# A change to a kernel

A Trainium2 kernel in raw Bass. Each change is traced through the code before it is run; then its result is given, and at the end why.

## The inputs

From the reference program:

~~~python
D_MODEL = 1024
BATCH = 1
SEQ = 256
DEPTH = 2
CHUNK = 64
N_A = DEPTH // 2
N_B = DEPTH - N_A
N_DENSE = (DEPTH + 1) // 2
N_MOE = DEPTH // 2
GMLP_CHUNK = 128
A_FFN = 6 * D_MODEL
A_HALF = A_FFN // 2
A_GROUPS = 8
A_GROUP_DIM = A_HALF // A_GROUPS
B_HEAD_DIM = 64
B_HEADS = D_MODEL // B_HEAD_DIM
Q_BLOCK = 128
D_FF = ((8 * D_MODEL // 3 + 255) // 256) * 256
N_EXPERTS = 8
TOP_K = 2
D_EXPERT = 7 * D_MODEL // 2
RMS_EPS = 1e-6
NEG_INF = -1e30
HEAD_DIM = 64
ROT_DIM = HEAD_DIM // 4
ROPE_THETA = 500000.0
DIL_GROUPS = ((128, 1), (512, 4), (2048, 16))
HEADS_PER_DIL_GROUP = 2
N_HEADS_A = len(DIL_GROUPS) * HEADS_PER_DIL_GROUP
N_HEADS_B = 6
N_HEADS_M = 4
MOBA_BLOCK = 256
MOBA_TOPK = 3
MOBA_Q_CHUNK = 32
N_MEM = 256
D_FF_2 = 4 * D_MODEL
N_BRANCH = 3
WIDTH_A = N_HEADS_A * HEAD_DIM
WIDTH_A_OUT = HEADS_PER_DIL_GROUP * HEAD_DIM
WIDTH_B = N_HEADS_B * HEAD_DIM
WIDTH_M = N_HEADS_M * HEAD_DIM
D_IN = 3 * WIDTH_A + 3 * WIDTH_B + WIDTH_M + N_BRANCH * D_MODEL
def setup_inputs(seed=0):
    out = dict(first_inputs(seed))
    for name, value in second_inputs(seed + 1).items():
        if name != "x":
            out[name + "_2"] = value
    return out
def setup_inputs(seed=0):
    import zlib
    import numpy as np
    out = dict(_drawn_inputs(seed))
    spreads = {}
    factors = {'a_v_norm_g': 3.173,
     'kv_norm_g': 8.0,
     'kv_b_f': 3.658,
     'k_norm_g': 3.925,
     'b_norm_g': 4.478,
     'q_norm_g': 8.0,
     'norm_mix_2': 3.945,
     'norm_mem_2': 8.0}
    for name, (base, spread) in spreads.items():
        noise = np.random.default_rng([zlib.crc32(name.encode()), seed]).standard_normal(out[name].shape)
        drawn = base * np.exp(spread * noise) if base else spread * noise
        out[name] = jnp.asarray(drawn.astype(out[name].dtype))
    for name, factor in factors.items():
        out[name] = (out[name] * factor).astype(out[name].dtype)
    return out
~~~

## The kernel

This version passes the check below. Parts that the changes do not touch are left out, as marked.

~~~python
from contextlib import ExitStack
import concourse.bass as bass
from concourse import mybir
F32 = mybir.dt.float32
F32R = mybir.dt.float32r
BF16 = mybir.dt.bfloat16
I32 = mybir.dt.int32
U32 = mybir.dt.uint32
ALU = mybir.AluOpType
ACT = mybir.ActivationFunctionType
AX = mybir.AxisListType
P = 128
S = 256
NT = S // P
D = 1024
KC = D // P
BANK = 512
EPS = 1e-6
DEPTH = 2
HD = 64
# ... lines 21 to 26 left out
HEADS = D // HD
N_EXP = 8
# ... lines 29 to 33 left out
W_A, W_B, W_M = 384, 384, 256
# ... lines 35 to 44 left out
C_ID, C_TRI, C_IOTA, C_ONES, C_COS = 0, 128, 256, 384, 640
# ... lines 46 to 50 left out
G_K, G_Q, G_BF, G_L = 48, 49, 50, 51
N_SML = G_L + DEPTH * 3 * KC
GATES = [0, 1, 4, 5, 2, 3]
QKVG = [("kv", 0), ("kv", 1), ("bi", 0), ("bi", 1), ("kv", 2), ("kv", 3), ("bi", 2), ("bi", 3)]
# ... lines 55 to 99 left out
T_NUM, T_BANK, T_PREV = {}, {}, {}
def number_fills():
    last = [None, None]
    for where, keys in (("first", T_FIRST), ("layer", T_LAYER)):
        if where == "layer":
            last = [None, None]
        for n, k in enumerate(keys):
            bank = k[-1] % 2
# ... lines 108 to 126 left out
def expert_units():
    keys = []
# ... lines 129 to 147 left out
def items_layer():
    out = []
    for t in range(NT):
        a = []
        for hh in range(H_A):
            tiles = []
            for g, (diag, off) in enumerate(((CAUSAL, NEAR), (D4, D4OFF), (D16, D16OFF))):
                head = 2 * g + hh
# ... lines 156 to 158 left out
             for h in range(H_B)]
        m = [(H_A + h, [(12 + h, 6 + h // 2, kt, ("m", h), None, None) for kt in range(NT)])
             for h in range(H_M)]
        if t == 0:
            out += [(t, a), (t, b)]
        else:
            out += [(t, a[0:1]), (t, a[1:2]), (t, b[0:3]), (t, b[3:6])]
# ... lines 166 to 173 stand in the diff
            w_layer, out):
    ctx = ExitStack()
    with ctx:
        def sb(name, shape, dt=F32):
            return ctx.enter_context(nc.sbuf_tensor(name, shape, dt))
        def sem(name):
            return ctx.enter_context(nc.semaphore(name))
        raw = sb("raw", [P, RING, UNIT])
# ... lines 182 to 185 left out
        x_hi = sb("x_hi", [P, KC, S], F32R)
        x_lo = sb("x_lo", [P, KC, S], F32R)
        t_hi = sb("t_hi", [P, KC, S], F32R)
        t_lo = sb("t_lo", [P, KC, S], F32R)
        gu = sb("gu", [P, NT, BANK])
        pr = sb("pr", [P, NT, BANK])
        arena = sb("arena", [P, 6 * NT * D])
        qz = sb("qz", [P, HEADS, S])
        kT = sb("kT", [P, KC, S])
        cst = sb("cst", [P, N_CST])
# ... lines 196 to 204 stand in the diff
        rs = sb("rs", [P, 2 * HEADS])
        rsn = sb("rsn", [P, len(LATE), NT])
        ssv = sb("ssv", [P, NT, NA])
        nmx = sb("nmx", [P, 2, 8])
        sums = sb("sums", [P, NT, HEADS])
        rsum = sb("rsum", [P, NT, HEADS])
        npass_i = sb("npass_i", [P, 1], I32)
        ident = cst[:, C_ID:C_ID + P]
# ... lines 213 to 215 left out
        ones = cst[:, C_ONES:C_ONES + P]
        ones2 = cst[:, C_ONES:C_ONES + S]
        mask_f = gu[:, :, :].rearrange("p t n -> p (t n)")[:, 0:N_MASK * P]
        def slab(n, width=NT * D, at=0):
            return arena[:, n * NT * D + at:n * NT * D + at + width]
        v_a = slab(0, NT * A_HALF).rearrange("p (t n) -> p t n", t=NT)
        gv_b = slab(3, A_HALF)
        wsT = slab(4, A_GROUPS * P, at=D).rearrange("p (g i) -> p g i", g=A_GROUPS)
        ws = slab(5, A_GROUPS * P).rearrange("p (g j) -> p g j", g=A_GROUPS)
        wsr = slab(5).rearrange("p (t g i) -> p t g i", t=NT, g=A_GROUPS)
        k_t = slab(0).rearrange("p (t n) -> p t n", t=NT)
        v_t = slab(1).rearrange("p (t n) -> p t n", t=NT)
# ... lines 228 to 238 stand in the diff
        dispg = slab(0, NT * SLOTS, at=D + 256).rearrange("p (t n) -> p t n", t=NT)
        comb = slab(0, S, at=D + 512)
        ye = slab(1, D)
        lg = slab(1, NT * 8, at=D).rearrange("p (t n) -> p t n", t=NT)
        mx8 = slab(1, NT * 8, at=D + 16).rearrange("p (t n) -> p t n", t=NT)
        mi8 = slab(1, NT * 8, at=D + 32).bitcast(U32).rearrange("p (t n) -> p t n", t=NT)
        mif = slab(1, NT * 8, at=D + 48).rearrange("p (t n) -> p t n", t=NT)
# ... lines 246 to 259 left out
        Y = ctx.enter_context(nc.psum_tensor("Y", [P, 4, BANK], F32))
        U = ctx.enter_context(nc.psum_tensor("U", [P, 2, BANK], F32))
        T = ctx.enter_context(nc.psum_tensor("T", [P, 2, BANK], F32))
# ... lines 263 to 266 left out
        def pair(n):
            return [U[:, t, :] for t in range(NT)] if n % 2 == 0 else [Y[:, t, :] for t in range(NT)]
        side = [Y[:, NT + t, :] for t in range(NT)]
# ... lines 270 to 279 left out
        s_rest = sem("s_rest")
# ... lines 281 to 284 left out
        s_wf = sem("s_wf")
        s_wr = sem("s_wr")
# ... lines 287 to 289 left out
        s_zero = sem("s_zero")
# ... lines 291 to 295 left out
        t_filled = sem("t_filled")
        t_split = sem("t_split")
        t_done = sem("t_done")
# ... lines 299 to 303 left out
        proj_out = sem("proj_out")
        hid_act = sem("hid_act")
        hid_ready = sem("hid_ready")
        v_ready = sem("v_ready")
        sp_v = sem("sp_v")
        sp_a = sem("sp_a")
        h_done = sem("h_done")
        v_step = sem("v_step")
        f_diag = sem("f_diag")
# ... lines 313 to 318 stand in the diff
        p_turned = sem("p_turned")
        pT_a = sem("pT_a")
        pT_v = sem("pT_v")
        pv_done = sem("pv_done")
        gate_tile0 = sem("gate_tile0")
        bi_tile0 = sem("bi_tile0")
        o0_turned = sem("o0_turned")
# ... lines 326 to 330 left out
        r_wr = sem("r_wr")
# ... lines 332 to 361 left out
        def filled(key, l=None):
            n = T_NUM[key] + 1
            return n if l is None else l * N_TL + n
# ... lines 365 to 367 left out
        def proj(key, l=None):
            n = PROJ[key] + 1
            return n if l is None else l * N_PL + n
# ... lines 371 to 376 left out
        def xr_no(key, l=None):
            n = XRS[key] + 1
            return n if l is None else l * 2 + n
        def rs_no(key, l=None):
            n = LATE[key] + 1
            return n if l is None else l * 3 + n
        def h_no(stage, t, l=None):
            n = H_STAGE[stage] * NT + t + 1
            return n if l is None else l * (2 * NT) + n
# ... lines 386 to 391 stand in the diff
            return rsn[:, LATE[key], t:t + 1]
        def sums_no(key, l=None):
            n = ["ad", "fd", "bo", "wo", "md"].index(key) + 1
            return n if l is None else l * 2 + n
        def item_no(i, l=None):
            return i + 1 if l is None else l * N_I2 + N_I1 + i + 1
        def pj_no(br, t, l):
# ... lines 399 to 409 left out
        def _(sp):
            sp.dma_start(ident, cst_d[:, C_ID:C_ID + P]).then_inc(s_const, 16)
            sp.dma_start(h[:, 0, :], x[0, 0:P, :]).then_inc(s_x[0], 16)
            sp.dma_start(sml[:, :], sml_d).then_inc(s_const, 16)
            for u in range(N_FIRST):
                if u == 1:
                    sp.dma_start(h[:, 1, :], x[0, P:S, :]).then_inc(s_x[1], 16)
# ... lines 417 to 442 left out
                sp.wait_ge(xr_ready, xr_no("M") + DEPTH * 2 + t + 1)
                sp.dma_start(out[0, t * P:(t + 1) * P, :], xr[:, t, :]).then_inc(s_out, 16)
            sp.wait_ge(s_out, NT * 16)
        @block.gpsimd
        def _(pool):
            pool.wait_ge(loaded[1], 16)
            pool.dma_start(gv_b, gv_d.partition_broadcast(P)).then_inc(s_gv, 16)
# ... lines 450 to 457 stand in the diff
            pool.wait_ge(o_done, o_no(1, DEPTH - 1))
            pool.dma_start(gfin, gfin_d.partition_broadcast(P)).then_inc(s_gfin, 16)
        @block.scalar
        def _(act):
            at = [0]
            def hi(u, l=None):
                s = unit_slot(u)
                n = LANDED[u]
                act.wait_ge(loaded[s], n if l is None else l * (N_LAYER // RING * 16) + n)
                if u >= RING:
                    n = u + 1 - RING
                    act.wait_ge(unit_used, n if l is None else l * N_LAYER + n)
                act.activation(w_hi[:, s, :], raw[:, s, :], ACT.Copy).then_inc(hi_ready, 1)
            def ahead(key, l=None):
                end = N_FIRST if l is None else N_FIRST + N_LAYER
                while at[0] < min(UNITS[key] + AHEAD + 1, end):
                    hi(at[0], l)
                    at[0] += 1
# ... lines 476 to 480 left out
            def split_rows(name, dest, gain, l=None, groups=4, start=0):
                for g in range(start, groups):
                    act.wait_ge(t_filled, filled((name, g), l))
# ... lines 484 to 487 left out
                    else:
                        for i in range(4):
                            last = act.activation(dest[:, k0 + i, tok], T[:, b, i * P:(i + 1) * P], ACT.Copy,
                                                  scale=gain[:, k0 + i:k0 + i + 1])
# ... lines 492 to 500 left out
            def evac(key, dest, func, banks, norm, l=None):
# ... lines 502 to 505 left out
                last.then_inc(proj_out, 1)
# ... lines 507 to 529 left out
            def split_hidden(key, chunks, l=None):
                buf = key[1] % 2
                for b in range(chunks // 2):
                    k = (*key, b) if chunks == 4 else key
                    act.wait_ge(t_filled, filled(k, l))
                    d = t_hi[:, 4 * buf + 2 * b:4 * buf + 2 * b + 2, :]
                    act.activation(d.rearrange("p k n -> p (k n)"), T[:, T_BANK[k], :], ACT.Copy).then_inc(t_split, 1)
            def split_o0(dest, chunks, l=None):
                act.wait_ge(o0_turned, 1 if l is None else l + 2)
                for g in range(2):
                    k = slice(4 * g, min(4 * g + 4, chunks))
                    n = k.stop - k.start
                    act.activation(dest[:, k, 0:P], Y[:, g, 0:n * P].rearrange("p (k n) -> p k n", k=n),
                                   ACT.Copy).then_inc(o0_hi, 1)
            def softmax(items, beside, l=None):
                beside(-1)
                for i in range(-1, len(items)):
# ... lines 547 to 554 left out
                    act.wait_ge(mx_ready, item_no(i + 1, l))
# ... lines 556 to 562 left out
            def pT_copy(i, l):
                act.wait_ge(p_turned, item_no(i, l))
                act.activation(pT_sb[:, 0:BANK], U[:, 0, :], ACT.Copy).then_inc(pT_a, 1)
# ... lines 566 to 577 left out
            def spatial():
                for j in range(1, NT * A_GROUPS, 2):
                    t, g = j // A_GROUPS, j % A_GROUPS
                    act.wait_ge(t_filled, filled(("sp", j)))
                    act.activation(v_a[:, t, g * A_GD:(g + 1) * A_GD], T[:, T_BANK["sp", j], 0:A_GD], ACT.Identity,
                                   bias=sml[:, G_BT + g:G_BT + g + 1]).then_inc(sp_a, 1)
# ... lines 584 to 589 left out
            root("KV", NT)
            def evac_part(key, banks):
                name, c = key
                dest = {"kv": (k_t, v_t), "bi": (q_t, gate_t)}[name][c // 2]
                evac(key, lambda t: dest[:, t, c % 2 * BANK:(c % 2 + 1) * BANK],
                     ACT.Sigmoid if name == "bi" and c >= 2 else ACT.Copy, banks, "KV")
            evac_part(QKVG[0], pair(0))
            split_rows("nB", t_hi, gains(G_B), groups=2)
# ... lines 598 to 618 stand in the diff
                                   scale=late("KV", 0)).then_inc(gate_tile0, 1)
                if AHEAD1[i + 1]:
                    ahead(AHEAD1[i + 1])
            softmax(ITEMS1, beside1)
            ahead(("bi", 3, 1))
            act.wait_ge(unit_used, used(("bi", 3, 1)))
            act.activation(gate_t[:, 1, BANK:2 * BANK], side[1], ACT.Sigmoid, scale=late("KV", 1)).then_inc(proj_out, 1)
            split_rows("oT", x_hi, None, start=2)
# ... lines 627 to 629 left out
            act.activation(gw[:, :, 1:2], gw[:, :, 0:1], ACT.Exp).then_inc(r_exp, 1)
            act.wait_ge(unit_used, N_FIRST)
            act.sem_inc(e_used, RING)
            def gather_hi(e, b, n):
                act.wait_ge(e_gath, n)
                act.activation(x_hi[:, 4 * b:4 * b + 4, tokens(e)], Y[:, 3 - b, :].rearrange("p (k n) -> p k n", k=4),
                               ACT.Copy).then_inc(e_ghi, 1)
# ... lines 637 to 641 left out
            with act.Fori(0, npass) as ps:
# ... lines 643 to 647 left out
                def e_hi_next():
# ... lines 649 to 652 left out
                    act.activation(w_hi[:, s, :], e_raw(k), ACT.Copy).then_inc(e_hi, 1)
# ... lines 654 to 663 left out
                for g in range(N_STEP):
# ... lines 665 to 677 left out
                    act.activation(t_hi[:, 4 * (g % 2):4 * (g % 2) + 4, 0:SLOTS],
                                   T[:, g % 2, :].rearrange("p (k n) -> p k n", k=4), ACT.Copy).then_inc(e_thi, 1)
# ... lines 680 to 687 left out
            for l in range(DEPTH):
# ... lines 689 to 709 left out
                def ahead_gate(b):
                    key, hf = gate_unit(b)
# ... lines 712 to 738 left out
        def _(dve):
            at = [0]
            steps = [0]
            def order(ins):
                steps[0] += 1
                ins.then_inc(v_step, 1)
                dve.wait_ge(v_step, steps[0])
# ... lines 746 to 749 left out
            def ahead(key, l=None):
                end = N_FIRST if l is None else N_FIRST + N_LAYER
                while at[0] < min(UNITS[key] + AHEAD + 1, end):
                    lo(at[0], l)
                    at[0] += 1
# ... lines 755 to 797 left out
            def gated(key, other, l=None):
                if key != ("au", 0):
                    ahead((*key, 1), l)
                if key[1] > 0:
                    before = (key[0], key[1] - 1)
# ... lines 803 to 822 left out
            def split_hidden(key, chunks, l=None):
                buf = key[1] % 2
                for b in range(chunks // 2):
# ... lines 826 to 828 left out
                    dve.tensor_tensor(t_lo[:, sl, :].rearrange("p k n -> p (k n)"), T[:, T_BANK[k], :],
                                      t_hi[:, sl, :].rearrange("p k n -> p (k n)").bitcast(F32),
                                      ALU.subtract).then_inc(t_done, 1)
# ... lines 832 to 848 left out
            def softmax(items, beside, finish, l=None):
                for i in range(-1, len(items)):
                    if i >= 0:
                        n = sum(len(o[1]) for o in items[i][1]) * P
                        dve.wait_ge(p_turned, item_no(i, l))
                        dve.tensor_copy(pT_sb[:, BANK:n], U[:, 1, 0:n - BANK]).then_inc(pT_v, 1)
                    if i + 1 < len(items):
                        outs = items[i + 1][1]
                        w = len(outs[0][1]) * P
                        dve.wait_ge(l_filled, item_no(i + 1, l))
# ... lines 859 to 864 left out
                    if i >= 0 and (i + 1 == len(items) or items[i + 1][0] != items[i][0]):
                        dve.wait_ge(pv_done, item_no(i, l))
# ... lines 867 to 883 left out
            for c in range(NA):
                ahead(("av", c, 1))
                if c == 3:
                    for i in range(2):
                        dve.wait_ge(t_filled, filled(("wsT", i)))
                        dve.tensor_copy(wsT[:, 4 * i:4 * i + 4, :].rearrange("p g n -> p (g n)"),
                                        T[:, T_BANK["wsT", i], :]).then_inc(t_done, 1)
                    dve.wait_ge(t_done, filled(("wsT", 1)))
                    dve.memset(wsT[HD:P, :, 0:HD], 0.0)
                dve.wait_ge(proj_out, proj(("av", c)))
# ... lines 894 to 904 left out
            dve.tensor_copy(identb[:, :], ident).then_inc(s_bf, 1)
            dve.tensor_copy(maskb[:, :, :].rearrange("p m n -> p (m n)"), mask_f).then_inc(s_bf, 1)
            dve.wait_ge(s_bf, 2)
            dve.wait_ge(s_rest, 16)
            order(dve.tensor_reduce(ss[:, :], ssv[:, :, :], AX.X, ALU.add))
            dve.tensor_scalar(var[:, 0:NT], ss[:, :], 1.0 / A_HALF, EPS, ALU.mult, ALU.add).then_inc(n_var, 1)
            inverse(NT, "V")
            for t in range(NT):
                dve.tensor_scalar(wsr[:, t, :, :].rearrange("p g i -> p (g i)"), wsT[:, :, :].rearrange("p g i -> p (g i)"),
                                  rs[:, t:t + 1], None, ALU.mult).then_inc(v_ready, 1)
            ahead(("au", 0, 1))
            for j in range(0, NT * A_GROUPS, 2):
                t, g = j // A_GROUPS, j % A_GROUPS
                dve.wait_ge(t_filled, filled(("sp", j)))
                dve.tensor_scalar(v_a[:, t, g * A_GD:(g + 1) * A_GD], T[:, T_BANK["sp", j], 0:A_GD],
                                  sml[:, G_BT + g:G_BT + g + 1], None, ALU.add).then_inc(sp_v, 1)
            dve.wait_ge(sp_v, A_GROUPS * NT // 2)
            dve.wait_ge(sp_a, A_GROUPS * NT // 2)
            dve.sem_inc(t_done, NT * A_GROUPS)
# ... lines 924 to 926 left out
            row_scale(h, "F")
            dve.wait_ge(rs_ready, rs_no("F"))
            mlp("fu", "fd", NF, 2, 1, None)
            add_and_split(("fd", NF - 2), ("fd", NF - 1), ("kv", 0, 0), "nKV", gains(G_KV))
            after_h("F")
            row_scale(h, "KV")
            dve.wait_ge(rs_ready, rs_no("KV"))
# ... lines 934 to 944 stand in the diff
                    last = dve.tensor_reduce(var[:, t * HEADS:(t + 1) * HEADS],
                                             sq_t[:, t, :].rearrange("p (o d) -> p o d", d=HD), AX.X, ALU.add)
                order(last)
                dve.tensor_scalar(var[:, :], var[:, :], 1.0 / HD, EPS, ALU.mult, ALU.add).then_inc(n_var, 1)
                ahead(after)
                inverse(2 * HEADS, key)
                for t in range(NT):
                    r3 = rows[:, t, :].rearrange("p (o d) -> p o d", d=HD)
                    last = dve.tensor_tensor(r3, r3, rs[:, t * HEADS:(t + 1) * HEADS].unsqueeze(2).to_broadcast([P, HEADS, HD]),
                                             ALU.mult)
                last.then_inc(v_ready, 1)
            ahead(("kv", 0, 1))
            split_rows("nB", t_hi, t_lo, gains(G_B), groups=2)
# ... lines 958 to 969 stand in the diff
            dve.wait_ge(t_done, filled(("fT", 0)))
# ... lines 971 to 996 stand in the diff
            def finish1(t):
                over_sums(t, HEADS).then_inc(o_done, 1)
            def beside1(i):
                if AHEAD1[i + 1]:
                    ahead(AHEAD1[i + 1])
                if i == N_I1 - 2:
                    dve.wait_ge(o_done, o_no(0))
                    dve.wait_ge(proj_out, proj(("bi", 2)))
# ... lines 1005 to 1008 left out
            dve.wait_ge(proj_out, proj(("bi", 3)))
# ... lines 1010 to 1032 left out
            dve.tensor_tensor(gw[:, :, 0:1], mx8[:, :, 1:2], mx8[:, :, 0:1], ALU.subtract).then_inc(r_diff, 1)
# ... lines 1034 to 1066 left out
            def gather_lo(e, b, n):
                dve.wait_ge(e_ghi, n)
                dve.tensor_tensor(x_lo[:, 4 * b:4 * b + 4, tokens(e)], Y[:, 3 - b, :].rearrange("p (k n) -> p k n", k=4),
                                  x_hi[:, 4 * b:4 * b + 4, tokens(e)].bitcast(F32), ALU.subtract).then_inc(e_glo, 1)
# ... lines 1071 to 1075 left out
            with dve.Fori(0, npass) as ps:
# ... lines 1077 to 1083 left out
                def e_lo_next():
# ... lines 1085 to 1087 left out
                    dve.tensor_tensor(w_lo[:, s, :], e_raw(k), w_hi[:, s, :].bitcast(F32), ALU.subtract).then_inc(e_lo, 1)
# ... lines 1089 to 1096 left out
                for g in range(N_STEP):
# ... lines 1098 to 1100 left out
                    dve.tensor_tensor(pr[:, 0, :], gu[:, 0, :], U[:, 1, :], ALU.mult).then_inc(e_hid, 1)
# ... lines 1102 to 1105 left out
                    dve.tensor_tensor(t_lo[:, sl, 0:SLOTS], T[:, g % 2, :].rearrange("p (k n) -> p k n", k=4),
                                      t_hi[:, sl, 0:SLOTS].bitcast(F32), ALU.subtract).then_inc(e_tlo, 1)
# ... lines 1108 to 1110 left out
                    if s == 3:
                        dve.wait_ge(e_turn, n0 + (e + 1))
                        dve.tensor_copy(comb, Y[:, 2, 0:S]).then_inc(e_comb, 1)
# ... lines 1114 to 1120 left out
            for l in range(DEPTH):
# ... lines 1122 to 1127 left out
                if l == 0:
                    dve.wait_ge(e_scat, npass * (N_EXP * E_SCAT) + E_SCAT // 2)
# ... lines 1130 to 1132 left out
                if l == 0:
                    dve.wait_ge(e_scat, npass * (N_EXP * E_SCAT) + E_SCAT)
# ... lines 1135 to 1148 left out
                dve.wait_ge(proj_out, proj(("in", NQ - 1), l))
                for t in range(NT):
# ... lines 1151 to 1157 left out
                        last = dve.tensor_tensor(rot[:, f], a, b, ALU.mult)
                    order(last)
                    dve.tensor_tensor(x1, rot[:, 0], rot[:, 1], ALU.subtract)
                    last = dve.tensor_tensor(x2, rot[:, 2], rot[:, 3], ALU.add)
                    if t == 0:
                        order(last)
                last.then_inc(v_ready, 1)
                def ahead_gate(b):
# ... lines 1166 to 1171 stand in the diff
                        r = slice(half * HD, (half + 1) * HD)
                        last = dve.tensor_scalar(qz[r, 4 * g + half:4 * g + 4:2, :],
                                                 T[r, T_BANK["qT2", g], :].rearrange("p (k n) -> p k n", k=2),
                                                 HD ** -0.5, None, ALU.mult)
                    last.then_inc(t_done, 1)
                ahead_gate(1)
                for g in range(4):
                    dve.wait_ge(t_filled, filled(("kT2", g), l))
                    dve.tensor_copy(kT[:, 2 * g:2 * g + 2, :].rearrange("p k n -> p (k n)"),
                                    T[:, T_BANK["kT2", g], :]).then_inc(t_done, 1)
# ... lines 1182 to 1185 left out
                for g, n in ((2, 4), (3, 2)):
                    dve.wait_ge(t_split, split(("oT2", g), l))
                    k = slice(4 * (g - 2), 4 * (g - 2) + n)
                    dve.tensor_tensor(t_lo[:, k, P:S], T[:, g % 2, 0:n * P].rearrange("p (k n) -> p k n", k=n),
                                      t_hi[:, k, P:S].bitcast(F32), ALU.subtract).then_inc(t_done, 1)
# ... lines 1191 to 1208 left out
                dve.wait_ge(proj_out, proj(("in", NQ + GATES[-1]), l))
# ... lines 1210 to 1228 left out
            for t in range(NT):
# ... lines 1230 to 1236 left out
                dve.tensor_scalar(var[:, one], ss[:, one], 1.0 / D, EPS, ALU.mult, ALU.add).then_inc(n_var, 1)
# ... lines 1238 to 1241 left out
                dve.scalar_tensor_tensor(xr[:, t, :], h[:, t, :], rs[:, one], gfin, ALU.mult, ALU.mult).then_inc(xr_ready, 1)
        @block.tensor
        def _(pe):
# ... lines 1245 to 1248 left out
            def up_unit(key, hf, banks, a_hi, a_lo, l=None):
                pe.wait_ge(lo_ready, used((*key, hf), l))
                for t in range(NT):
                    last = up_tile(key, hf, t, banks, a_hi, a_lo)
                last.then_inc(unit_used, 1)
            def up_moved(key, banks, name, rows, ready, l=None):
                for t, hf in ((0, 0), (0, 1), (1, 0), (1, 1)):
# ... lines 1256 to 1258 left out
                    pe.wait_ge(lo_ready, used((*key, hf), l))
                    pe.wait_ge(t_done, filled((name, 2 * t + hf), l))
# ... lines 1261 to 1268 left out
            def up_tile(key, hf, t, banks, a_hi, a_lo):
                s = unit_slot(UNITS[(*key, hf)])
                for q in range(4):
                    kc = 4 * hf + q
# ... lines 1273 to 1280 left out
            def beside_unit(key, hf, first, a_hi, a_lo, l=None):
                if hf == 0 and not first:
                    pe.wait_ge(proj_out, proj(key, l) - 1)
                up_unit(key, hf, side, a_hi, a_lo, l)
# ... lines 1285 to 1320 left out
            def out_moved(key, turned, rows, ready, between, l=None, beside_first=False):
                part = lambda i: (x_hi[:, 2 * i:2 * i + 2, :], x_lo[:, 2 * i:2 * i + 2, :])
                for t, i in ((0, 0), (0, 1), (1, 0), (1, 1)):
# ... lines 1324 to 1328 left out
                    if t == 1 or not beside_first:
                        pe.wait_ge(t_done, filled((turned, 2 * t), l))
# ... lines 1331 to 1333 left out
                pe.wait_ge(t_done, filled((turned, 3), l))
                down_last_two([(key, 2), (key, 3)], [part(2), part(3)], between, l)
            def fill(key, l=None):
                prev = T_PREV[key]
                if prev is not None:
                    pe.wait_ge(t_done, filled(prev, l))
                return T[:, T_BANK[key], :]
            def turn_rows(name, rows, l=None, groups=4, start=0):
                for g in range(start, groups):
                    bank = fill((name, g), l)
# ... lines 1344 to 1347 left out
                    last.then_inc(t_filled, 1)
            def turn_hidden(key, chunks, l=None):
                pe.wait_ge(hid_ready, hid(key, l))
                for b in range(chunks // 2):
                    k = (*key, b) if chunks == 4 else key
                    bank = fill(k, l)
# ... lines 1354 to 1357 left out
                    last.then_inc(t_filled, 1)
            def project(key, n, a_hi, a_lo, l=None):
                if n >= 2:
                    pe.wait_ge(proj_out, proj(key, l) - 2)
                up(key, pair(n), a_hi, a_lo, l)
            def mlp(name, dname, n_chunks, chunks, per, between, l=None, moved=None):
                def downs(c, units):
                    last_fill = (name, c, chunks // 2 - 1) if chunks == 4 else (name, c)
                    pe.wait_ge(t_done, filled(last_fill, l))
# ... lines 1367 to 1389 left out
                pe.wait_ge(t_done, filled((name, c, 1) if chunks == 4 else (name, c), l))
# ... lines 1391 to 1393 left out
            def spatial():
                for j in range(NT * A_GROUPS):
                    t, g = j // A_GROUPS, j % A_GROUPS
                    pe.wait_ge(v_ready, t + 1)
                    if j < 2:
                        bank = fill(("sp", j))
                    else:
                        pe.wait_ge((sp_v, sp_a)[j % 2], j // 2)
                        bank = T[:, T_BANK["sp", j], :]
                    pe.matmul(bank[:, 0:A_GD], wsr[:, t, g, :], v_a[:, t, g * A_GD:(g + 1) * A_GD], start=True, stop=True)\
                        .then_inc(t_filled, 1)
            def turn_o0(chunks, l=None):
                pe.wait_ge(*((xr_ready, xr_no("O0")) if l is None else (o_done, o_no(0, l))))
# ... lines 1407 to 1409 left out
            def softmax(items, value, beside, l=None):
                def logits(i):
                    if i >= 1:
                        pe.wait_ge(p_ready, item_no(i - 1, l))
                    c = 0
                    for o, tiles in items[i][1]:
                        for head, kp, kt, v, mask, forget in tiles:
# ... lines 1417 to 1425 stand in the diff
                    last.then_inc(l_filled, 1)
                logits(0)
                beside(-1)
                for i in range(len(items)):
                    t, outs = items[i]
                    pe.wait_ge(p_ready, item_no(i, l))
                    n = sum(len(tiles) for _, tiles in outs)
# ... lines 1433 to 1440 left out
                    pe.wait_ge(pT_a, item_no(i, l))
                    pe.wait_ge(pT_v, item_no(i, l))
# ... lines 1443 to 1460 left out
            for c in range(NA):
# ... lines 1462 to 1465 left out
                if c == 2:
                    pe.wait_ge(s_wsp, 16)
                    for i in range(2):
                        bank = fill(("wsT", i))
                        for q in range(4):
                            last = pe.transpose(bank[:, q * P:(q + 1) * P], ws[:, 4 * i + q, :], ident)
                        last.then_inc(t_filled, 1)
# ... lines 1473 to 1522 stand in the diff
                    u, t = n // NT, n % NT
                    beside_half(("bi", 2 + u // 2), u % 2, t, t_hi, t_lo, signal=bi_tile0 if n == 6 else None)
            softmax(ITEMS1, lambda tile: v_t[:, tile[2], tile[3][1] * HD:(tile[3][1] + 1) * HD], beside1)
            pe.wait_ge(o0_done, o0_no())
            o_tile = lambda t: pe.wait_ge(xr_ready, xr_no("O"))
            out_moved("bo", "oT", xr, o_tile, lambda: turn_first("nM", h, h_tile("B")), beside_first=True)
            pe.wait_ge(r_wr, 1)
            for t in range(NT):
# ... lines 1531 to 1533 left out
                pe.wait_ge(t_done, filled(("nM", 2 * t + 1)))
# ... lines 1535 to 1544 left out
            pe.matmul(U[:, 0, 32:32 + N_EXP], ones, chosen[:, 1, :], start=False, stop=True).then_inc(r_place, 1)
            pe.wait_ge(xr_ready, xr_no("M"))
            def gather(b, disp_no):
                pe.wait_ge(e_disp, disp_no)
                for q in range(4):
                    kc = 4 * b + q
# ... lines 1551 to 1559 left out
            with pe.Fori(0, npass) as ps:
# ... lines 1561 to 1568 left out
                def e_up(g):
# ... lines 1570 to 1574 left out
                    for j in range(4):
# ... lines 1576 to 1578 left out
                        for q in range(4):
                            kc = 4 * (j % 2) + q
# ... lines 1581 to 1636 left out
            for l in range(DEPTH):
# ... lines 1638 to 1649 left out
                def gates(b):
                    key, hf = gate_unit(b)
                    beside_unit(key, hf, b == 0, x_hi, x_lo, l)
                def gates_half(n):
                    key, hf = gate_unit(n // NT)
# ... lines 1655 to 1664 left out
                for name, cols in (("qT2", q_at), ("kT2", k_at)):
                    for g in range(4):
                        bank = fill((name, g), l)
                        for i in range(2):
                            rows, c = cols[2 * g + i]
# ... lines 1670 to 1674 left out
                def value(tile):
                    which, head = tile[3]
                    rows, c = {"a": (qkv, a0 + 2 * W_A), "b": (qkv, b0 + 2 * W_B), "m": (km, W_M)}[which]
# ... lines 1678 to 1681 left out
                for g, n in ((2, 4), (3, 2)):
                    bank = fill(("oT2", g), l)
# ... lines 1684 to 1739 left out
def laid_out(np, a):
    def cols(w, width=BANK):
        return w.reshape(2, 4, P, -1, width).transpose(3, 0, 2, 1, 4).reshape(-1, 2, P, 4 * width)
    def rows(w):
# ... lines 1744 to 1761 left out
    for l in range(DEPTH):
        proj = np.concatenate([a["w_proj_a_2"][l], a["w_proj_m_2"][l], a["w_proj_b_2"][l]], axis=0)
# ... lines 1764 to 1768 left out
def kernel(**inputs):
# ... lines 1770 to 1774 left out
    sml = np.zeros((P, N_SML), f32)
# ... lines 1776 to 1778 left out
    sml[:, G_K] = np.tile(a["k_norm_g"], 2)
    sml[:, G_Q] = np.tile(a["q_norm_g"][0], 2)
# ... lines 1781 to 1799 left out
~~~

## The check

Each version is built for the chip and then run in the instruction-level simulator with its race detector on. The run must end, and the outputs must be finite and agree with the reference within bounds. A version can fail by a data race, a semaphore race, a deadlock, NaN or inf, wrong values, a read of memory that it has not written, or a refusal by the build. The simulator fills memory that was never written with NaN and refuses most reads of bytes that still belong to an earlier tile.

## Change 1, to the kernel above

~~~diff
--- before.py
+++ after.py
@@ -166,8 +166,8 @@
         out.append((t, m))
     return out
 ITEMS1, ITEMS2 = items_first(), items_layer()
-BESIDE1 = [[0], [1], [2], [3], [4, 6], [5], [7]]
-AHEAD1 = [("bi", 2, 0), ("bi", 2, 0), ("bi", 2, 1), ("bi", 2, 1), ("bi", 3, 0), None, None]
+BESIDE1 = [[0, 1], [2], [3], [4], [6], [5], [7]]
+AHEAD1 = [("bi", 2, 0), ("bi", 2, 1), ("bi", 2, 1), ("bi", 2, 1), ("bi", 3, 0), None, None]
 BESIDE2 = [[6, 7], [8, 9], [10, 11], [12, 13], [14, 15], [16, 17], [18, 19], [20], [21]]
 N_I1, N_I2 = len(ITEMS1), len(ITEMS2)
 def program(nc, x, mem, cst_d, masks_d, sml_d, gv_d, gm_d, gfin_d, a_w_spatial, kv_f, m_w_router, w_first, w_expert,
@@ -196,9 +196,8 @@
         sml = sb("sml", [P, N_SML])
         identb = sb("identb", [P, P], BF16)
         maskb = sb("maskb", [P, N_MASK, P], BF16)
-        wf = sb("wf", [P, KC, HEADS])
-        wr = sb("wr", [P, KC, N_EXP])
-        wr2 = sb("wr2", [P, KC, 2 * N_EXP], F32R)
+        wf2 = sb("wf2", [P, KC, 2 * HEADS], F32R)
+        wr2 = wf2[:, :, 0:2 * N_EXP]
         ss = sb("ss", [P, NT])
         var = sb("var", [P, 2 * HEADS])
         sd = sb("sd", [P, 2 * HEADS])
@@ -228,11 +227,11 @@
         q_t = slab(2).rearrange("p (t n) -> p t n", t=NT)
         gate_t = slab(3).rearrange("p (t n) -> p t n", t=NT)
         sq_t = slab(4).rearrange("p (t n) -> p t n", t=NT)
-        sel = slab(5).rearrange("p (h j) -> p h j", h=HEADS)
-        fz = sq_t[:, 0, 0:S]
-        fa = sq_t[:, 0, S:2 * S]
-        fe = sq_t[:, 0, 2 * S:3 * S]
-        ncum = sq_t[:, 1, 0:S]
+        k_more = slab(5).rearrange("p (h n) -> p h n", h=KC)
+        fz, fa, fe, ncum = [qz[:, i, :] for i in range(4)]
+        wf = kT[:, 0, 0:KC * HEADS].rearrange("p (k n) -> p k n", k=KC)
+        wr = kT[:, 1, 0:KC * N_EXP].rearrange("p (k n) -> p k n", k=KC)
+        gq = slab(3, 1)
         diag = pr[:, :, 0:P]
         gm_b = slab(0, D)
         disp = slab(0, NT * SLOTS, at=D).rearrange("p (t n) -> p t n", t=NT)
@@ -313,6 +312,9 @@
         f_z = sem("f_z")
         f_e = sem("f_e")
         ncum_ready = sem("ncum_ready")
+        s_ncum = sem("s_ncum")
+        f_wf = sem("f_wf")
+        odd_done = sem("odd_done")
         l_filled = sem("l_filled")
         mx_ready = sem("mx_ready")
         p_ready = sem("p_ready")
@@ -386,6 +388,17 @@
         def layer_gain(l, j):
             at = G_L + (l * 3 + j) * KC
             return sml[:, at:at + KC]
+        def keys_of(head):
+            return kT[:, head, :] if head < KC else k_more[:, head - KC, :]
+        def four_keys(g, half):
+            part = kT if g < 2 else k_more
+            return part[0:HD, 4 * (g % 2) + half:4 * (g % 2) + 4:2, :]
+        def four_queries(g, half):
+            return qz[0:HD, 4 * g + half:4 * g + 4:2, :]
+        def turned_heads(name, g, half):
+            return T[half * HD:(half + 1) * HD, T_BANK[name, g], :].rearrange("p (k n) -> p k n", k=2)
+        def odd_no(name, g):
+            return (0 if name == "kT" else 4) + g + 1
         def token_tile(g):
             return g // 2, 4 * (g % 2), slice(g // 2 * P, (g // 2 + 1) * P)
         def late(key, t):
@@ -450,8 +463,13 @@
             pool.dma_start(ws, a_w_spatial[0].rearrange("g i j -> i g j")).then_inc(s_wsp, 16)
             pool.dma_start(mask_f, masks_d).then_inc(s_mask, 16)
             pool.dma_start(cst[:, P:N_CST], cst_d[:, P:N_CST]).then_inc(s_rest, 16)
-            pool.dma_start(wf[:, :, :], kv_f.rearrange("(kc p) n -> p kc n", p=P)).then_inc(s_wf, 16)
-            pool.dma_start(wr[:, :, :], m_w_router[0].rearrange("(kc p) n -> p kc n", p=P)).then_inc(s_wr, 16)
+            pool.dma_start(wf, kv_f.rearrange("(kc p) n -> p kc n", p=P)).then_inc(s_wf, 16)
+            pool.dma_start(wr, m_w_router[0].rearrange("(kc p) n -> p kc n", p=P)).then_inc(s_wr, 16)
+            pool.memset(qz[HD:HD + 1, :, :], 1.0).then_inc(s_zero, 1)
+            pool.wait_ge(ncum_ready, 1)
+            pool.dma_start(kT[HD:HD + 1, :, :], ncum[0:KC, :]).then_inc(s_ncum, 16)
+            pool.dma_start(k_more[HD:HD + 1, :, :], ncum[KC:HEADS, :]).then_inc(s_ncum, 16)
+            pool.wait_ge(l_filled, item_no(N_I1 - 1))
             pool.memset(qz[:, :, :], 0.0).then_inc(s_zero, 1)
             pool.wait_ge(xr_ready, xr_no("O"))
             pool.dma_start(gm_b, gm_d.partition_broadcast(P)).then_inc(s_gm, 16)
@@ -598,21 +616,34 @@
             ahead(("kv", 1, 0))
             split_rows("nB", t_hi, gains(G_B), start=2)
             evac_part(QKVG[1], pair(1))
+            act.wait_ge(f_z, 1)
+            act.activation(fe[0:HEADS, :], fa[0:HEADS, :], ACT.Exp).then_inc(f_e, 1)
             ahead(("bi", 0, 0))
+            act.wait_ge(f_z, 2)
+            act.activation(fe[0:HEADS, :], fa[0:HEADS, :], ACT.Ln).then_inc(f_e, 1)
             root("K", 2 * HEADS)
-            for n in range(2, 4):
-                evac_part(QKVG[n], pair(n))
+            evac_part(QKVG[2], pair(2))
+            def odd_heads(name, dest, g, gain):
+                act.wait_ge(t_filled, filled((name, g)))
+                act.activation(dest(g, 1), turned_heads(name, g, 1), ACT.Copy, scale=gain[HD:P, :]).then_inc(odd_done, 1)
+            g_k = sml[:, G_K:G_K + 1]
+            ahead(("bi", 1, 0))
+            for g in range(2):
+                odd_heads("kT", four_keys, g, g_k)
+            evac_part(QKVG[3], pair(3))
+            for g in range(2, 4):
+                odd_heads("kT", four_keys, g, g_k)
             ahead(("kv", 2, 0))
             root("Q", 2 * HEADS)
-            ahead(("kv", 2, 1))
-            act.wait_ge(f_z, 1)
-            act.activation(fe[0:HEADS, :], fa[0:HEADS, :], ACT.Exp).then_inc(f_e, 1)
             evac_part(("kv", 2), side)
-            act.wait_ge(f_z, 2)
-            act.activation(fe[0:HEADS, :], fa[0:HEADS, :], ACT.Ln).then_inc(f_e, 1)
+            for g in range(2):
+                odd_heads("qT", four_queries, g, gq)
+            ahead(("kv", 3, 0))
+            for g in range(2, 4):
+                odd_heads("qT", four_queries, g, gq)
             def beside1(i):
-                if i in (-1, 3):
-                    evac_part(QKVG[{-1: 5, 3: 6}[i]], side)
+                if i in (-1, 2):
+                    evac_part(*{-1: (QKVG[5], pair(0)), 2: (QKVG[6], side)}[i])
                 if i == 4:
                     act.wait_ge(bi_tile0, 1)
                     act.activation(gate_t[:, 0, BANK:2 * BANK], side[0], ACT.Sigmoid,
@@ -934,11 +965,11 @@
             for t in range(NT):
                 last = dve.tensor_scalar(diag[:, t, :], ident, late("KV", t), None, ALU.mult)
             last.then_inc(f_diag, 1)
-            dve.tensor_copy(sel, ident[:, 0:HEADS].unsqueeze(2).to_broadcast([P, HEADS, P]))
-            dve.wait_ge(s_wr, 16)
-            order(dve.tensor_copy(wr2[:, :, 0:N_EXP], wr[:, :, :]))
-            dve.tensor_tensor(wr2[:, :, N_EXP:2 * N_EXP], wr[:, :, :], wr2[:, :, 0:N_EXP].bitcast(F32),
-                              ALU.subtract).then_inc(r_wr, 1)
+            dve.tensor_scalar(gq[:, :], sml[:, G_Q:G_Q + 1], HD ** -0.5, None, ALU.mult)
+            dve.wait_ge(s_wf, 16)
+            order(dve.tensor_copy(wf2[:, :, 0:HEADS], wf))
+            dve.tensor_tensor(wf2[:, :, HEADS:2 * HEADS], wf, wf2[:, :, 0:HEADS].bitcast(F32),
+                              ALU.subtract).then_inc(f_wf, 1)
             def head_norm(rows, key, after):
                 for t in range(NT):
                     order(dve.tensor_tensor(sq_t[:, t, :], rows[:, t, :], rows[:, t, :], ALU.mult))
@@ -958,12 +989,6 @@
             ahead(("kv", 1, 0))
             split_rows("nB", t_hi, t_lo, gains(G_B), start=2)
             ahead(("kv", 1, 1))
-            dve.wait_ge(proj_out, proj(("kv", 1)))
-            head_norm(k_t, "K", ("bi", 0, 0))
-            ahead(("bi", 1, 1))
-            dve.wait_ge(proj_out, proj(("bi", 1)))
-            head_norm(q_t, "Q", ("kv", 2, 0))
-            order(dve.memset(sq_t[:, :, :], 0.0))
             dve.wait_ge(t_filled, filled(("fT", 0)))
             order(dve.tensor_copy(fe[0:HEADS, :], T[0:HEADS, 0, S:2 * S]))
             dve.tensor_tensor(fz[0:HEADS, :], T[0:HEADS, 0, 0:S], fe[0:HEADS, :], ALU.mult).then_inc(t_done, 1)
@@ -971,26 +996,36 @@
             order(dve.tensor_scalar(fz[0:HEADS, :], fz[0:HEADS, :], sml[0:HEADS, G_BF:G_BF + 1], None, ALU.add))
             order(dve.tensor_scalar(fe[0:HEADS, :], fz[0:HEADS, :], -1.0, None, ALU.mult))
             dve.tensor_tensor(fa[0:HEADS, :], fe[0:HEADS, :], fz[0:HEADS, :], ALU.min).then_inc(f_z, 1)
-            ahead(("kv", 2, 1))
+            dve.wait_ge(s_wr, 16)
+            order(dve.tensor_copy(wr2[:, :, 0:N_EXP], wr))
+            dve.tensor_tensor(wr2[:, :, N_EXP:2 * N_EXP], wr, wr2[:, :, 0:N_EXP].bitcast(F32),
+                              ALU.subtract).then_inc(r_wr, 1)
             dve.wait_ge(f_e, 1)
             dve.tensor_scalar(fa[0:HEADS, :], fe[0:HEADS, :], 1.0, None, ALU.add).then_inc(f_z, 1)
-            for g in range(4):
-                dve.wait_ge(t_filled, filled(("kT", g)))
-                dve.tensor_scalar(kT[:, 2 * g:2 * g + 2, :].rearrange("p k n -> p (k n)"), T[:, T_BANK["kT", g], :],
-                                  sml[:, G_K:G_K + 1], None, ALU.mult).then_inc(t_done, 1)
+            dve.wait_ge(proj_out, proj(("kv", 1)))
+            head_norm(k_t, "K", ("bi", 0, 0))
             dve.wait_ge(f_e, 2)
             order(dve.scalar_tensor_tensor(fa[0:HEADS, :], fz[0:HEADS, :], 0.0, fe[0:HEADS, :], ALU.min, ALU.subtract))
             dve.tensor_tensor_scan(ncum[0:HEADS, :], ones2[0:HEADS, :], fa[0:HEADS, :], 0.0, ALU.mult, ALU.subtract).then_inc(ncum_ready, 1)
+            def even_heads(name, dest, g, gain):
+                dve.wait_ge(t_filled, filled((name, g)))
+                dve.tensor_scalar(dest(g, 0), turned_heads(name, g, 0), gain[0:HD, :], None, ALU.mult).then_inc(t_done, 1)
+            g_k = sml[:, G_K:G_K + 1]
+            ahead(("bi", 1, 0))
+            for g in range(2):
+                even_heads("kT", four_keys, g, g_k)
+            ahead(("bi", 1, 1))
+            for g in range(2, 4):
+                even_heads("kT", four_keys, g, g_k)
+            dve.wait_ge(proj_out, proj(("bi", 1)))
+            head_norm(q_t, "Q", ("kv", 2, 0))
+            ahead(("kv", 2, 1))
+            dve.wait_ge(s_ncum, 32)
+            for g in range(2):
+                even_heads("qT", four_queries, g, gq)
             ahead(("kv", 3, 0))
-            dve.wait_ge(s_zero, 1)
-            for g in range(4):
-                dve.wait_ge(t_filled, filled(("qT", g)))
-                for half in range(2):
-                    r = slice(half * HD, (half + 1) * HD)
-                    last = dve.tensor_scalar(qz[r, 4 * g + half:4 * g + 4:2, :],
-                                             T[r, T_BANK["qT", g], :].rearrange("p (k n) -> p k n", k=2),
-                                             sml[r, G_Q:G_Q + 1], HD ** -0.5, ALU.mult, ALU.mult)
-                last.then_inc(t_done, 1)
+            for g in range(2, 4):
+                even_heads("qT", four_queries, g, gq)
             ahead(("kv", 3, 1))
             def output_gate(t):
                 dve.tensor_tensor(xr[:, t, :], xr[:, t, :], gate_t[:, t, :], ALU.mult).then_inc(xr_ready, 1)
@@ -1166,6 +1201,7 @@
                     key, hf = gate_unit(b)
                     ahead((*key, hf), l)
                 ahead_gate(0)
+                dve.wait_ge(s_zero, 2)
                 for g in range(4):
                     dve.wait_ge(t_filled, filled(("qT2", g), l))
                     for half in range(2):
@@ -1417,9 +1453,11 @@
                             dst = logit_bank[:, c:c + P]
                             q = qz[:, head, items[i][0] * P:(items[i][0] + 1) * P]
                             keys = slice(kt * P, (kt + 1) * P)
-                            last = pe.matmul(dst, q, kT[:, kp, keys], start=True, stop=forget is None and mask is None)
-                            if forget is not None:
-                                last = pe.matmul(dst, sel[:, forget, :], ncum[:, keys], start=False, stop=mask is None)
+                            if forget is None:
+                                last = pe.matmul(dst, q, kT[:, kp, keys], start=True, stop=mask is None)
+                            else:
+                                r = slice(0, HD + 1)
+                                last = pe.matmul(dst, q[r, :], keys_of(forget)[r, keys], start=True, stop=mask is None)
                             if mask is not None:
                                 last = pe.matmul(dst, identb[:, :], maskb[:, mask, :], start=False, stop=True)
                             c += P
@@ -1473,50 +1511,60 @@
             pe.wait_ge(proj_out, proj(("av", NA - 1)))
             mlp("au", "ad", NA, 4, 2, lambda: turn_first("nF", h, h_tile("A")))
             mlp("fu", "fd", NF, 2, 1, lambda: turn_first("nKV", h, h_tile("F")), moved=("nF", h, h_tile("A")))
+            def forget_rows():
+                pe.wait_ge(f_wf, 1)
+                bank = fill(("fT", 0))
+                for kc in range(KC):
+                    w_f = [wf2[:, kc, n * HEADS:(n + 1) * HEADS] for n in range(2)]
+                    for n, (w, part) in enumerate(((w_f[0], x_hi), (w_f[0], x_lo), (w_f[1], x_hi))):
+                        last = pe.matmul(bank[0:HEADS, 0:S], w, part[:, kc, :],
+                                         start=n == 0 and kc == 0, stop=n == 2 and kc == KC - 1)
+                pe.wait_ge(f_diag, 1)
+                pe.wait_ge(s_rest, 16)
+                for t in range(NT):
+                    last = pe.matmul(bank[0:HEADS, S + t * P:S + (t + 1) * P], ones[:, 0:HEADS], diag[:, t, :], start=True, stop=True)
+                last.then_inc(t_filled, 1)
+            def turn_heads(name, rows, groups):
+                for g in groups:
+                    before = odd_no(name, g) - 2
+                    if before > 0:
+                        pe.wait_ge(odd_done, before)
+                    bank = fill((name, g))
+                    for i in range(2):
+                        for t in range(NT):
+                            c = (2 * g + i) * P
+                            last = pe.transpose(bank[:, i * S + t * P:i * S + (t + 1) * P], rows[:, t, c:c + P], ident)
+                    last.then_inc(t_filled, 1)
             for n in range(4):
                 if n == 0:
                     up_moved(QKVG[0], pair(0), "nKV", h, h_tile("F"))
                 else:
                     if n == 2:
                         pe.wait_ge(t_done, filled(("nB", 3)))
+                        forget_rows()
                     if n >= 2:
                         pe.wait_ge(proj_out, proj(QKVG[n]) - 2)
                     for hf in range(2):
                         up_unit(QKVG[n], hf, pair(n), *((x_hi, x_lo) if QKVG[n][0] == "kv" else (t_hi, t_lo)))
                         if n == 1 and hf == 0:
                             turn_rows("nB", h, start=2)
+                        if n == 3 and hf == 0:
+                            pe.wait_ge(v_ready, NT + 1)
+                            turn_heads("kT", k_t, range(2))
                 if n == 0:
                     turn_rows("nB", h, groups=2)
-            pe.wait_ge(s_wf, 16)
-            bank = fill(("fT", 0))
-            for n, part in enumerate((x_hi, x_lo)):
-                for kc in range(KC):
-                    last = pe.matmul(bank[0:HEADS, 0:S], wf[:, kc, :], part[:, kc, :].bitcast(F32),
-                                     start=n == 0 and kc == 0, stop=n == 1 and kc == KC - 1)
-            pe.wait_ge(f_diag, 1)
-            pe.wait_ge(s_rest, 16)
-            for t in range(NT):
-                last = pe.matmul(bank[0:HEADS, S + t * P:S + (t + 1) * P], ones[:, 0:HEADS], diag[:, t, :], start=True, stop=True)
-            last.then_inc(t_filled, 1)
-            def turn_heads(name, rows):
-                for g in range(4):
-                    bank = fill((name, g))
-                    for i in range(2):
-                        for t in range(NT):
-                            c = (2 * g + i) * P
-                            last = pe.transpose(bank[:, i * S + t * P:i * S + (t + 1) * P], rows[:, t, c:c + P], ident)
-                    last.then_inc(t_filled, 1)
+            turn_heads("kT", k_t, range(2, 4))
             for hf in range(2):
                 beside_unit(("kv", 2), hf, True, x_hi, x_lo)
-            pe.wait_ge(v_ready, NT + 1)
-            turn_heads("kT", k_t)
-            beside_unit(("kv", 3), 0, False, x_hi, x_lo)
             pe.wait_ge(v_ready, NT + 2)
-            turn_heads("qT", q_t)
-            beside_unit(("kv", 3), 1, False, x_hi, x_lo)
+            turn_heads("qT", q_t, range(2))
+            pe.wait_ge(proj_out, proj(("bi", 1)))
+            up_unit(("kv", 3), 0, pair(0), x_hi, x_lo)
+            turn_heads("qT", q_t, range(2, 4))
+            up_unit(("kv", 3), 1, pair(0), x_hi, x_lo)
             pe.wait_ge(t_done, filled(("qT", 3)))
-            pe.wait_ge(proj_out, proj(("bi", 1)))
-            pe.wait_ge(ncum_ready, 1)
+            pe.wait_ge(odd_done, odd_no("qT", 3))
+            pe.wait_ge(s_ncum, 32)
             pe.wait_ge(s_bf, 2)
             def beside1(i):
                 for n in BESIDE1[i + 1]:
~~~

### Trace

1. Hunks in diff order:
 - BESIDE1/AHEAD1 are regrouped; there are still 7 entries each.
 - `wf2` [128,8,32] replaces `wf`, `wr` and `wr2`; `wr2` becomes `wf2[:, :, 0:16]`.
 - `k_more` takes slab 5. `fz, fa, fe, ncum` become `qz` planes 0 to 3. `wf` and `wr` are views of `kT` planes 0 and 1. `gq` is one column of slab 3.
 - New semaphores: `s_ncum`, `f_wf`, `odd_done`. New helpers for even and odd heads.
 - Pool: the loads go into `kT`; row 64 of `qz` is set to 1.0; two DMAs move `ncum` to row 64 of `kT` and `k_more`; the `qz` memset to zero waits for `l_filled`.
 - ACT: Exp/Ln move earlier; odd heads are copied out of T.
 - DVE: wf2 split, forget chain moved, even heads, a wait on `s_ncum`; the layer loop waits for `s_zero` 2.
 - PE: forget logits become a 65-row matmul; `forget_rows` and `turn_heads` are rearranged; kv 3 uses `pair(0)`.

2. Are the `wf`/`wr` bytes in `kT` read before they are overwritten? `wf` is `kT[:, 0, 0:128]` and `wr` is `kT[:, 1, 0:64]`. DVE waits `s_wf` 16 and `s_wr` 16 before its reads. The first overwrites are the heads of `kT` g=0, which need `t_filled` for ("kT", 0), which PE fills after `pe.wait_ge(v_ready, NT + 1)`. DVE gives that increment in `head_norm(k_t...)`, after both splits in its FIFO queue. The row-64 DMA waits `ncum_ready`, later still. Closed by `v_ready`.

3. Does `wr2` overwrite `wf2` while PE reads it? Both use columns 0 to 15. DVE writes `wr2` after `dve.wait_ge(t_filled, filled(("fT", 0)))`; that increment hangs on the last matmul of `forget_rows`, behind all its wf2 reads, and the Trainium skill's TensorE page states that MATMULs complete in program order. PE reads `wf2` after `f_wf` 1. Closed.

4. Counts of T. The fills remain nB, fT, kT 0 to 3, qT 0 to 3, with DVE's `t_done` in the same order. For ACT, `odd_no` gives kT 1 to 4 and qT 5 to 8. The PE wait is `odd_no - 2`: kT 0 and 1 need none, kT 2 needs 1, kT 3 needs 2, qT 0 needs 3, qT 3 needs 6. Banks alternate, so this frees the correct bank. At the end PE waits `odd_done` 8 before later use. DVE reads partitions 0 to 63 and ACT 64 to 127 of one bank; the Trainium skill's PSUM page says that different quadrants of a bank do not collide. Consistent.

5. Is there a wait cycle? PE runs kv 1, then `forget_rows` (needs `f_wf`, `f_diag`, `s_rest`), then bi 0. ACT evacuates kv 1 before waiting `f_z` 1; DVE reaches `f_z` 1 once fT is filled, and then waits `f_e` 1. `head_norm` K waits for proj kv 1, already given. PE turns kT 0 and 1 after bi 1 half 0; DVE does `ahead(("bi", 1, 0))` before waiting for those fills, so lo can run. DVE's `s_ncum` 32 depends on pool, which waits only `ncum_ready`. No cycle shows.

6. The 65-row matmul: `q[r, :]` and `keys_of(forget)[r, keys]` with r = 0:65. Rows 0 to 63 come from even heads on DVE and odd heads on ACT; row 64 of the queries is 1.0 and row 64 of the keys is ncum of that head (heads 0 to 7 in `kT`, 8 to 15 in `k_more`). The product adds ncum, as the removed `sel` matmul did. PE waits `t_done` qT 3, `odd_done` 8 and `s_ncum` 32. Row 64 of `qz` is set by a pool memset ahead of the DMAs on the pool queue. Values agree.

7. `gq` lies at `gate_t[:, 0, 0]`. DVE writes it before `head_norm`; ACT and DVE read it at the qT step. `gate_t` is first written by the bi 2 evacuation in `beside1(2)`, behind PE's waits for `t_done` qT 3 and `odd_done` 8. Closed. Slab 5 was `wsr`, read by `spatial`, long finished before kT.

8. The forget planes in `qz`: `ncum` is `qz[:, 3, :]`, written on partitions 0 to 15. Who overwrites plane 3? `four_queries(0, half)` is `qz[0:HD, half:4:2, :]`: half 0 gives planes 0 and 2, half 1 gives planes 1 and 3. So ACT, not DVE, writes `fa` and `ncum`, by `odd_heads("qT", four_queries, g, gq)` at g=0. The readers of `ncum` are the two pool DMAs, `ncum[0:KC, :]` and `ncum[KC:HEADS, :]`, which complete on `s_ncum`.

9. Is the ACT write ordered after those DMA reads? ACT's wait there is only `act.wait_ge(t_filled, filled((name, g)))`. PE gives that after `v_ready` NT+2, `odd_done` 3 and `t_done` of the previous fill in that bank (a kT fill). `v_ready` NT+2 comes from `head_norm(q_t, "Q", ...)` on DVE. DVE's `dve.wait_ge(s_ncum, 32)` stands after `head_norm` Q and after `ahead(("kv", 2, 1))`. So `v_ready` NT+2 does not carry the DMA's completion.

10. Other paths to ACT: `s_ncum` is new and its printed waiters are DVE at that line and PE before the softmax. ACT's preceding `evac_part(("kv", 2), side)` depends on the kv 2 matmuls, whose lo units are made by `ahead` calls before the `s_ncum` wait. Pool's next signal, the zero memset, is later. `f_z`/`f_e` come before `ncum` exists. The scan that writes `ncum` is ordered, by DVE order before `v_ready`; the DMA reads are not. The overlap is exact: partitions 0 to 15 of plane 3. DVE's own half writes planes 0 and 2, which the DMA does not read, so the wait guards the wrong engine.

11. Layer part: pool zeroes `qz` after `l_filled` of the last first-layer item, and DVE waits `s_zero` 2, where pool's first memset gave 1. Closed.

12. Ranking: steps 2 to 7 and 11 hold. Steps 8 to 10 leave an ACT write into `ncum` with no semaphore behind two DMA reads of it. In a usual timing the DMA may finish well ahead, so values might be right, but no printed line orders the two and a race detector should name it. The forecast is a data race on `qz` plane 3.

Verdict before the run: it fails with a data race (chance of passing: 17 in 100).

### Result

The version failed with a data race.

~~~text
RaceCondition: Single-core race (core 0)
WRITE(qz) without proper synchronization with prior op READ(qz) that updates s_ncum to 16, but this WRITE only waited on s_ncum >= 0. The prior op is SDMA packets on SWDGE queue 0 (qPoolDynamic) engines 0,1,2,3,4,5,6,7 (#6 on engine 0).
Prior Instruction I-1875 :  PL DMACopy wait:S[ncum_ready]>=1 out=[dt.float32@kT_set+131072:[[2048, 1], [256, 8], [1, 256]]] in=[dt.float32@qz_set+768:[[4096, 8], [1, 1], [1, 256]]] queue=qPoolDynamic mode=Copy oob_is_err=True cce_op=AluOpType.bypass single_packet=False ant_dge_precooked=False  update:S[s_ncum]+=16
Current Instruction I-2398 : ACT Activation wait:S[t_filled]>=63 out=[dt.float32@qz_set+256:[[4096, 64], [512, 2], [1, 256]]] in=[dt.float32@T_set+65536:[[1024, 64], [1, 512]], 0, dt.float32@arena_set+792576:[[12288, 64], [1, 1]], 0] func=ActivationFunctionType.Copy  update:S[odd_done]++1
~~~

## Trying a fix

Steps 8 to 10: I-2398 (ACT, `qz` offset 256, step 512) rewrites plane 3, offset 768, while I-1875 may still read it; ACT must wait for `s_ncum` 32. Likewise PE and pool's later zero memset need the unwaited row-64 memset finished: PE waits for `s_zero` 1.

~~~diff
--- before.py
+++ after.py
@@ -637,4 +637,5 @@
             root("Q", 2 * HEADS)
             evac_part(("kv", 2), side)
+            act.wait_ge(s_ncum, 32)
             for g in range(2):
                 odd_heads("qT", four_queries, g, gq)
@@ -1565,4 +1566,5 @@
             pe.wait_ge(t_done, filled(("qT", 3)))
             pe.wait_ge(odd_done, odd_no("qT", 3))
+            pe.wait_ge(s_zero, 1)
             pe.wait_ge(s_ncum, 32)
             pe.wait_ge(s_bf, 2)
~~~

Both DMAs add 16, so 32 means that both reads of `ncum` have ended before ACT writes any query plane. Pool needs only `ncum_ready`, whose `f_z` and `f_e` exchange precedes the new ACT wait, so no cycle forms. The second `s_zero` increment follows `l_filled`, hence follows PE's wait. The remaining risk is a hidden fault in the regrouped units or in left-out lines. Chance of passing: 80 in 100.

The patched version passed the check.

The run confirms that the two waits together pass; it tested neither alone, and the patched version was not run on a chip. `act.wait_ge(s_ncum, 32)` cures the named race and gives up the overlap of the two copies with ACT's first query heads. A wait by PE before `turn_heads("qT", q_t, range(2))` would serve too. "Pool needs only `ncum_ready`" is false: `pool.wait_ge(loaded[1], 16)` stands earlier.

## Why change 1 failed

The rule, from the Trainium skill's DMA page, is that only the full completion count shows that a DMA is done; for two copies of 16 each that is 32. A chip can be harmed: a late DMA would copy scaled queries as forget sums (not run). Before the change `ncum` lay in `sq_t`, which the query heads did not write and no printed DMA read.

The trace in hindsight. The trace's forecast was right, by the real cause; steps 8 to 10 decided it. Step 6 is incomplete at "Row 64 of `qz` is set by a pool memset ahead of the DMAs on the pool queue": that is issue order, and no printed wait of PE in the failing version covers the memset's `s_zero`, while `s_ncum` counts only the DMAs. The patched version adds `pe.wait_ge(s_zero, 1)` against this likely second fault, which no message names. The later increment of `s_zero` follows PE's wait through `l_filled`, so it cannot stand in for the first. Step 11's "Closed" holds for DVE but leaves out Pool's own two memsets of `qz`: they start at different partitions, so different cores may write row 64, and in the failing version no printed wait orders the second memset after the first. The same wait by PE now orders them, through `l_filled`. Step 5's "waits only `ncum_ready`" leaves out `pool.wait_ge(loaded[1], 16)`, earlier in Pool's queue. The failing run settles the doubt over another path from `s_ncum` to ACT: there was none.

To carry over. When a scratch row moves into a buffer that two engines later fill and a DMA reads it, check that each writing engine, by its own planes, is ordered after the DMA's full count; a wait on one of them covers the other only if a later semaphore carries it over.
